# A change to a kernel

A Trainium2 kernel in raw Bass. Each change is traced through the code before it is run; then its result is given, and at the end why.

## The inputs

From the reference program:

~~~python
D_MODEL = 1024
BATCH = 1
SEQ = 1024
DEPTH = 2
DEC_BATCH = 8
DEC_SEQ = 8
PAST_LEN = 8192
PAGE_SIZE = 128
N_MIXERS = 2
N_POOL_LAYERS = (DEPTH + 1) // 2
N_GLA_LAYERS = DEPTH // 2
EXPAND = 2
D_INNER = EXPAND * D_MODEL
POOL_WINDOWS = (2, 4, 8, 16)
N_POOL_GROUPS = len(POOL_WINDOWS)
POOL_GROUP = D_INNER // N_POOL_GROUPS
POOL_BUF = max(POOL_WINDOWS) - 1
GLA_HEADS = 4
GLA_DK = D_MODEL // 2
GLA_DV = D_INNER
GLA_HK = GLA_DK // GLA_HEADS
GLA_HV = GLA_DV // GLA_HEADS
GLA_RANK = 16
GLA_GATE_NORM = 16.0
GLA_CHUNK = 32
GLA_IN = 2 * GLA_DK + 2 * GLA_DV + GLA_RANK
EPS = 1e-6
F32 = jnp.float32
kernel_name = 'hybrid_pool_gla_adaln_step'
_drawn_inputs = setup_inputs
def setup_inputs(seed: int = 0) -> dict:
    key = jax.random.key(seed)
    ks = jax.random.split(key, 20)
    nrm = lambda k, s, sc: jax.random.normal(k, s, F32) * sc
    return {
        'x_prompt': nrm(ks[0], (BATCH, SEQ, D_MODEL), 1.0),
        'x_sample': nrm(ks[1], (DEC_BATCH, DEC_SEQ, D_MODEL), 1.0),
        'c_prompt': nrm(ks[2], (BATCH, D_MODEL), 1.0),
        'c_sample': nrm(ks[3], (DEC_BATCH, D_MODEL), 1.0),
        'state_pool': nrm(ks[4], (N_POOL_LAYERS, DEC_BATCH, POOL_BUF, D_INNER), 1.0),
        'state_gla': nrm(ks[5], (N_GLA_LAYERS, DEC_BATCH, GLA_HEADS, GLA_HK, GLA_HV), 1.0),
        'ada_w': nrm(ks[6], (DEPTH, D_MODEL, 3 * D_MODEL), 0.5 * D_MODEL ** -0.5),
        'ada_b': nrm(ks[7], (DEPTH, 3 * D_MODEL), 0.02),
        'norm_g': 1.0 + nrm(ks[8], (DEPTH, D_MODEL), 0.02),
        'pool_w_in': nrm(ks[9], (N_POOL_LAYERS, D_MODEL, 2 * D_INNER), D_MODEL ** -0.5),
        'pool_w_grp': nrm(ks[10], (N_POOL_LAYERS, N_POOL_GROUPS, POOL_GROUP, POOL_GROUP), POOL_GROUP ** -0.5),
        'pool_scale': 1.0 + nrm(ks[11], (N_POOL_LAYERS, D_INNER), 0.02),
        'pool_w_out': nrm(ks[12], (N_POOL_LAYERS, D_INNER, D_MODEL), D_INNER ** -0.5),
        'gla_w_in': nrm(ks[13], (N_GLA_LAYERS, D_MODEL, GLA_IN), D_MODEL ** -0.5),
        'gla_w_gate_up': nrm(ks[14], (N_GLA_LAYERS, GLA_RANK, GLA_DK), GLA_RANK ** -0.5),
        'gla_b_gate': nrm(ks[15], (N_GLA_LAYERS, GLA_DK), 0.1),
        'gla_norm_g': 1.0 + nrm(ks[16], (N_GLA_LAYERS, GLA_DV), 0.02),
        'gla_w_out': nrm(ks[17], (N_GLA_LAYERS, GLA_DV, D_MODEL), GLA_DV ** -0.5),
        'final_g': 1.0 + nrm(ks[18], (D_MODEL,), 0.02),
    }
def setup_inputs(seed=0):
    import zlib
    import numpy as np
    out = dict(_drawn_inputs(seed))
    spreads = {}
    factors = {'pool_scale': 8.0, 'gla_norm_g': 8.0, 'final_g': 2.896}
    for name, (base, spread) in spreads.items():
        noise = np.random.default_rng([zlib.crc32(name.encode()), seed]).standard_normal(out[name].shape)
        drawn = base * np.exp(spread * noise) if base else spread * noise
        out[name] = __import__('jax').numpy.asarray(drawn.astype(out[name].dtype))
    for name, factor in factors.items():
        out[name] = (out[name] * factor).astype(out[name].dtype)
    return out
~~~

## The kernel

This version passes the check below. Parts that the changes do not touch are left out, as marked.

~~~python
import concourse.bass as bass
from concourse import mybir
from contextlib import ExitStack
P = 128
D = 1024
DI = 2048
KD = D // P
NG = 4
GW = DI // NG
KG = GW // P
TP = 1024
NB = 8
TS = 8
NS = NB * TS
T = TP + NS
BUF = 15
SEG = BUF + TS
WE = BUF + TP + NB * SEG
SE0 = BUF + TP
RANK = 16
CH = 32
SUP = 4 * CH
# ... lines 23 to 28 stand in the diff
NVEC = 108
POOL_PLAN = [("U0", 1, "0"), ("U1", 1, "1"), ("U2", 1, "0"), ("U3", 1, "1"), ("Z0", 1, "0"),
             ("G01", 1, "10"), ("G23", 1, "10"), ("Z1", 1, "1"), ("Z2", 1, "0"), ("Z3", 1, "1"),
             ("O01", 1, "01"), ("O23", 1, "01"), ("O45", 1, "01"), ("O67", 1, "01")]
GLA_PLAN = [("Q", 1, "0"), ("K", 1, "1"), ("LG", 0, "0"), ("V0", 1, "1"), ("V1", 1, "0"), ("VT0", 0, "1"),
            ("V2", 1, "0"), ("VT1", 0, "1"), ("V3", 1, "0"), ("VT2", 0, "1"), ("VT3", 0, "1"),
            ("Z0", 1, "0"), ("Z1", 1, "0"), ("Z2", 1, "0"), ("ATT", 0, "1"), ("Z3", 1, "0"), ("NRM", 0, "1"),
            ("O01", 1, "01"), ("O23", 1, "01"), ("O45", 1, "01"), ("O67", 1, "01")]
FILL_START, FILL_STEP = 7, 2
MINIS = 11
class Plan:
    def __init__(self, rows):
        self.unit, self.slot, self.names, self.after = {}, {}, [], []
        self.set, self.place, self.in_set = [], [], [0, 0]
        for name, slots, sets in rows:
            self.unit[name] = len(self.set)
            for c in sets:
                self.set.append(int(c))
                self.place.append(self.in_set[int(c)])
                self.in_set[int(c)] += 1
            if slots:
                self.slot[name] = len(self.names)
                self.names.append(name)
                self.after.append(len(self.set))
        self.units, self.slots = len(self.set), len(self.names)
def trunk(nc, x_prompt, x_sample, c_prompt, c_sample, state_pool, state_gla, ada_w, ada_b, norm_g,
          pool_w_in, pool_w_grp, pool_scale, pool_w_out, gla_w_in, gla_w_gate_up, gla_b_gate,
          gla_norm_g, gla_w_out, final_g, y_prompt, y_sample, new_pool_prompt, new_gla_prompt,
          new_pool_sample, new_gla_sample):
    f32, f32r, i8 = mybir.dt.float32, mybir.dt.float32r, mybir.dt.int8
    ACT, ALU = mybir.ActivationFunctionType, mybir.AluOpType
    ds = bass.ds
    PP, GP = Plan(POOL_PLAN), Plan(GLA_PLAN)
    ctx = ExitStack()
    with ctx:
        def sb(name, shape, dt=f32, stack=ctx):
            return stack.enter_context(nc.sbuf_tensor(name, shape, dt))
        ident = sb("ident", [P, P])
# ... lines 67 to 76 stand in the diff
        gs_tmp = sb("gs_tmp", [P, NS])
        xT = sb("xT", [P, KD, T])
        oT = sb("oT", [P, KG, T])
        stage = sb("stage", [P, 2, 1024])
        w_hi = sb("w_hi", [P, 2, 1024], f32r)
        w_lo = sb("w_lo", [P, 2, 1024], f32r)
        G = sb("G", [P, WE + 1])
        PQ = sb("PQ", [P, 2 * (T + NS) + 364])
        SZ = sb("SZ", [P, T])
        early = ExitStack()
        ada_stage = sb("ada_stage", [P, KD, P], stack=early)
# ... lines 88 to 97 stand in the diff
        w_gl_hi = sb("w_gl_hi", [P, KD, RANK], f32r, stack=low_rank)
        w_gl_lo = sb("w_gl_lo", [P, KD, RANK], f32r, stack=low_rank)
        low_rank.close()
        S = sb("S", [P, GW])
        qd = sb("qd", [P, SUP])
        qs = sb("qs", [P, SUP])
        ks = sb("ks", [P, SUP])
        ksT = sb("ksT", [P, 2, P])
        att = sb("att", [P, 2, SUP])
        att_s = sb("att_s", [P, NS])
        att_hl = sb("att_hl", [P, 2, NS], f32r)
        ksm = sb("ksm", [P, 2, P], f32r)
# ... lines 110 to 115 stand in the diff
        start.close()
        end = ExitStack()
        y_rows = sb("y_rows", [P, NSUP + 1, D], stack=end)
        g_rows = sb("g_rows", [P, D], stack=end)
        squares = sb("squares", [P, D], stack=end)
        y_sum = sb("y_sum", [P, NSUP + 1], stack=end)
        y_rms = sb("y_rms", [P, NSUP + 1], stack=end)
        end.close()
        h_hi = sb("h_hi", [P, KD, T], f32r)
        h_lo = sb("h_lo", [P, KD, T], f32r)
        heads = ExitStack()
        qT = sb("qT", [P, T], stack=heads)
        kT = sb("kT", [P, T], stack=heads)
        L = sb("L", [P, T], stack=heads)
        Kp = sb("Kp", [P, 4, SUP], stack=heads)
        qd_s = sb("qd_s", [P, NS], stack=heads)
        ki_s = sb("ki_s", [P, NS], stack=heads)
        ks_s = sb("ks_s", [P, NS], stack=heads)
        ksT_s = sb("ksT_s", [P, P], stack=heads)
        v = sb("v", [P, NSUP, GW], stack=heads)
        v_s = sb("v_s", [P, GW], f32r, stack=heads)
        heads.close()
        start = ExitStack()
        ada0_gate = sb("ada0_gate", [P, 2, KD, 512], stack=start)
        start.close()
        between = ExitStack()
        sq_all = sb("sq_all", [P, KD, T], stack=between)
        between.close()
        a_hi = sb("a_hi", [P, KG, T], f32r)
        a_lo = sb("a_lo", [P, KG, T], f32r)
        s1 = PQ[:, 0:WE]
        s2 = PQ[:, 1300:1300 + WE]
        vT = [PQ[:, 0:T + NS], PQ[:, T + NS:2 * (T + NS)]]
        szT = [PQ[:, 0:T], PQ[:, T:2 * T], SZ[:], PQ[:, 0:T]]
        scaled = [SZ[:], PQ[:, T:2 * T]]
        sqo = [G[:, i * GW:(i + 1) * GW] for i in range(2)]
        rms_diag = G[:, 0:T]
        rms_row = G[:, 0:T]
        sqx = [PQ[:, i * 364:(i + 1) * 364] for i in range(4)]
        ht = [PQ[:, (4 + i) * 364:(5 + i) * 364] for i in range(2)]
        hto = [PQ[:, 6 * 364:7 * 364], G[:, KD * NS:KD * NS + 364]]
        hs = G[:, 0:KD * NS].rearrange("p (k t) -> p k t", k=KD)
        xrow = [G[:, 0:D], PQ[:, 0:D], PQ[:, 1300:1300 + D], SZ[:, 0:D], stage[:, 0, :]] + \
               [oT[:, i, 0:D] for i in range(KG)]
# ... lines 160 to 166 stand in the diff
        ps = [psA, psB]
        psX = ctx.enter_context(nc.psum_tensor("psX", [P, 2, 512], f32))
        X = [psX[:, i, :] for i in range(2)]
        ps_y = [psA[:, 0:2, :], psB[:, 0:2, :], psX[:, :, :]]
        def sem(name):
            return ctx.enter_context(nc.semaphore(name))
        c_loaded, vec_loaded, consts_ready = sem("c_loaded"), sem("vec_loaded"), sem("consts_ready")
        x_loaded = [sem(f"x_loaded{i}") for i in range(NSUP + 1)]
        ada0_loaded = [sem(f"ada0_loaded{i}") for i in range(6)]
        cT_done, vT_done, cs_ready, vec_ready = sem("cT_done"), sem("vecT_done"), sem("cs_ready"), sem("vec_ready")
        xT_done, xT_ready = sem("xT_done"), sem("xT_ready")
        mod_done, mod_ready, gate_ready = sem("mod_done"), sem("mod_ready"), sem("gate_ready")
        mod_rows_done, mod_rows_out = sem("mod_rows_done"), sem("mod_rows_out")
        sq_last_ready = sem("sq_last_ready")
        sq_ready, ss_done, std_ready, rstd_ready = sem("sq_ready"), sem("ss_done"), sem("std_ready"), sem("rstd_ready")
        ht_ready, hhi_ready, h_ready, hs_ready, hshi_ready = (sem("ht_ready"), sem("hhi_ready"), sem("h_ready"),
                                                              sem("hs_ready"), sem("hshi_ready"))
        hfull_ready, h_odd_ready = sem("hfull_ready"), sem("h_odd_ready")
        x_final = sem("x_final")
# ... lines 186 to 198 left out
        ada_loaded, mini_done, mini_free = sem("ada_loaded"), sem("mini_done"), sem("mini_free")
# ... lines 200 to 231 left out
        def split_slot(lay, plan, eng, g, j):
# ... lines 233 to 235 left out
            nc.scalar.activation(w_hi[:, j % 2, :], stage[:, j % 2, :], ACT.Copy).then_inc(lay.hi_done, 1)
# ... lines 237 to 242 left out
        def root(act, r, t):
            n0, w = NT[t]
            act.wait_ge(ss_done, 24 * r + 8 * t + 8)
            nc.scalar.activation(rstd[:, n0:n0 + w], ps[1][:, t, 0:w], ACT.Sqrt, bias=eps[:, 0:1],
                                 scale=1.0 / D).then_inc(std_ready, 1)
# ... lines 248 to 264 left out
        def norm_sums(pe, r):
            i = 0
            for t, (n0, w) in enumerate(NT):
                for k in range(KD):
# ... lines 269 to 272 left out
                    src = sq_all[:, k, n0:n0 + w] if r else sqx[i % 4][:, 0:w]
                    nc.tensor.matmul(ps[1][:, t, 0:w], ones[:], src, start=(k == 0),
# ... lines 275 to 283 left out
        def h_vector(dve, r, mod, before):
# ... lines 285 to 299 left out
            for i in range(0, 24, 2):
                if i in before:
                    before[i]()
                if i == 16:
                    a_s = mod[:, 8:16, 1:NC_].unsqueeze(3).broadcast_to([P, KD, NB, TS])
                    sh_s = mod[:, 0:8, 1:NC_].unsqueeze(3).broadcast_to([P, KD, NB, TS])
                    r_s = rstd[:, TP:T].rearrange("p (b t) -> p b t", b=NB).unsqueeze(1).broadcast_to([P, KD, NB, TS])
# ... lines 307 to 328 left out
        def h_scalar(act, r, mod, before):
            for i, (t, k) in enumerate(h_order[r]):
# ... lines 331 to 334 left out
                src = (hto if k % 2 else ht)[(i // 2) % 2][:, 0:w]
                nc.scalar.activation(h_hi[:, k, n0:n0 + w], src, ACT.Identity,
                                     bias=mod[:, k, 0:1]).then_inc(hhi_ready, 1)
                if k % 2:
                    act.wait_ge(hhi_ready, 24 * r + i + 1)
                    nc.scalar.activation(src, src, ACT.Identity, bias=mod[:, k, 0:1]).then_inc(hfull_ready, 1)
            act.wait_ge(hs_ready, 3 * r + 3)
            nc.scalar.activation(h_hi[:, :, TP:T], hs, ACT.Copy).then_inc(hshi_ready, 1)
        def mod_finish(dve, r, mod, k0, k1):
            g_b = vecT[:, V_NG + 8 * r + k0:V_NG + 8 * r + k1].unsqueeze(2).broadcast_to([P, k1 - k0, NC_])
# ... lines 345 to 382 left out
        def add_branch(dve, lay, plan, g, name, mod, chain):
            for half in range(2):
                m = int(name[1]) + half
                u = plan.unit[name] + half
                src = ps[plan.set[u]]
                dve.wait_ge(lay.unit_done, units(plan, g, u + 1))
                nc.vector.tensor_tensor(gs_tmp[:].rearrange("p (b t) -> p b t", b=NB),
                                        src[:, 2, N2P:N2P + NS].rearrange("p (b t) -> p b t", b=NB),
                                        mod[:, 16 + m, 1:NC_].unsqueeze(2).broadcast_to([P, NB, TS]),
                                        ALU.mult).then_inc(chain_v, 1)
                chain[0] += 1
                for t, n0, _, w in token_parts():
                    last = nc.vector.scalar_tensor_tensor(
                        out=xT[:, m, n0:n0 + w], in0=src[:, t, 0:w], scalar=mod[:, 16 + m, 0:1],
# ... lines 397 to 402 left out
        def gate_tile(dve, lay, plan, g, i, chain):
            u = plan.unit[f"Z{i}"]
            dve.wait_ge(lay.evac[plan.set[u]], evacs(plan, g, u))
            nc.vector.tensor_tensor(oT[:, i, :], oT[:, i, :], SZ[:], ALU.mult).then_inc(chain_v, 1)
            chain[0] += 1
            dve.wait_ge(chain_v, chain[0])
            nc.vector.tensor_copy(a_hi[:, i, :], oT[:, i, :]).then_inc(chain_v, 1)
            chain[0] += 1
            dve.wait_ge(chain_v, chain[0])
            nc.vector.tensor_tensor(a_lo[:, i, :], oT[:, i, :], a_hi[:, i, :].bitcast(f32),
                                    ALU.subtract).then_inc(lay.act_ready, 1)
            dve.wait_ge(lay.act_ready, g * KG + i + 1)
        def add_head(dve, g, name, chain):
            for half in range(2):
                m = int(name[1]) + half
                u = GP.unit[name] + half
                src, row = ps[GP.set[u]], scaled[half]
                dve.wait_ge(L1.unit_done, units(GP, g, u + 1))
                nc.vector.tensor_tensor(row[:, TP:T].rearrange("p (b t) -> p b t", b=NB),
                                        src[:, 2, N2P:N2P + NS].rearrange("p (b t) -> p b t", b=NB),
                                        mods[1][:, 16 + m, 1:NC_].unsqueeze(2).broadcast_to([P, NB, TS]),
                                        ALU.mult).then_inc(chain_v, 1)
                chain[0] += 1
                for t, n0, _, w in token_parts():
                    last = nc.vector.scalar_tensor_tensor(
                        out=row[:, n0:n0 + w], in0=src[:, t, 0:w], scalar=mods[1][:, 16 + m, 0:1],
# ... lines 429 to 435 left out
        def silu_out(act, lay, plan, g, i):
# ... lines 437 to 440 left out
            for t, (n0, w) in enumerate(NT):
                last = nc.scalar.activation(SZ[:, n0:n0 + w], ps[plan.set[u]][:, t, 0:w], ACT.Silu)
# ... lines 443 to 452 left out
        def _(sp):
            sp.dma_start(c_rows[0:1, :], c_prompt).then_inc(c_loaded, 16)
            sp.dma_start(c_rows[1:NC_, :], c_sample).then_inc(c_loaded, 16)
            for lo, src in ((V_ADAB, ada_b.rearrange("l (m p) -> (l m) p", p=P)),
# ... lines 457 to 461 left out
                sp.dma_start(vec_rows[lo:lo + src.shape[0], :], src).then_inc(vec_loaded, 16)
            for s in range(NSUP + 1):
                n = P if s < NSUP else NS
                src = x_prompt[0, s * P:(s + 1) * P, :] if s < NSUP else x_sample.rearrange("b t n -> (b t) n")
                sp.dma_start(xrow[s][0:n, :], src).then_inc(x_loaded[s], 16)
# ... lines 467 to 469 left out
            sp.dma_start(new_pool_sample[0, :, 0:BUF - TS, :], state_pool[0, :, TS:BUF, :]).then_inc(copied, 16)
            with sp.Fori(0, NG) as g:
                def load(j):
# ... lines 473 to 476 left out
                    if name[0] in "UZ":
                        src = w_in0[:, :, ds(g * GW + (DI if name[0] == "Z" else 0) + i * P, P)]
                        dst = dst.rearrange("p (k n) -> p k n", k=KD)
                    else:
                        src = (w_grp if name[0] == "G" else w_out0)[:, ds(g * KG, KG), i * P:(i + 2) * P]
                        dst = dst.rearrange("p (k n) -> p k n", k=KG)
                    sp.dma_start(dst, src).then_inc(L0.w_loaded[j % 2], 16)
                def load_ada(a, minis):
                    wait_apart(sp, mini_done, g * MINIS + minis + 1)
                    sp.dma_start(ada_stage[:], ada_v[1][:, :, ds(g * 6 * P + a * P, P)]).then_inc(ada_loaded, 16)
# ... lines 487 to 505 left out
            with sp.Fori(0, NG) as g:
# ... lines 507 to 519 left out
                def load(j):
# ... lines 521 to 523 left out
                    if name[0] == "O":
                        i = int(name[1])
                        src = w_out1[:, ds(g * KG, KG), i * P:(i + 2) * P]
                        dst = dst.rearrange("p (k n) -> p k n", k=KG)
                    else:
# ... lines 529 to 531 left out
                        src = w_in1[:, :, ds(col, P)]
                        dst = dst.rearrange("p (k n) -> p k n", k=KD)
                    sp.dma_start(dst, src).then_inc(L1.w_loaded[j % 2], 16)
# ... lines 535 to 552 left out
            sp.dma_start(g_rows[:], final_g.unsqueeze(0).broadcast_to([P, D])).then_inc(g_rows_loaded, 16)
            for i in range(4):
                sp.wait_ge(s0_stored[i], 16 * (1 + 2 * NG))
            sp.wait_ge(S_stored, 16 * (1 + NG))
            for s in range(NSUP + 1):
                n = P if s < NSUP else NS
                sp.wait_ge(y_evac, s + 1)
                dst = y_prompt[0, s * P:(s + 1) * P, :] if s < NSUP else y_sample.rearrange("b t n -> (b t) n")
                sp.dma_start(dst, y_rows[0:n, s, :]).then_inc(y_stored, 16)
            sp.wait_ge(y_stored, 16 * (NSUP + 1))
            sp.wait_ge(copied, 16)
        @block.gpsimd
        def _(pool):
            n = 0
            def link(ins):
                nonlocal n
                n += 1
                ins.then_inc(chain_p, 1)
                pool.wait_ge(chain_p, n)
            link(pool.memset(ident[:], 0.0))
            link(pool.affine_select(out=ident[:], in_=ident[:], compare_op=ALU.not_equal, fill=1.0, base=0,
                                    pattern=[[-1, P]], channel_multiplier=1))
            link(pool.memset(ones[:], 1.0))
# ... lines 576 to 585 stand in the diff
            for h in range(2):
                cs3 = causal_two[:, h, :].rearrange("p (b t) -> p b t", b=NB)
                link(pool.memset(cs3, 1.0))
                link(pool.affine_select(out=cs3, in_=cs3, compare_op=ALU.is_ge, fill=0.0, base=-NS * h,
                                        pattern=[[-TS, NB], [0, TS]], channel_multiplier=1))
                link(pool.affine_select(out=cs3, in_=cs3, compare_op=ALU.is_ge, fill=0.0, base=NS * h,
                                        pattern=[[TS, NB], [1, TS]], channel_multiplier=-1))
            link(pool.tensor_tensor(causal_two[:, 0, :], causal_two[:, 0, :], causal_two[:, 1, :], ALU.add))
            link(pool.tensor_copy(causal_s[:], causal_two[:, 0, :]))
            link(pool.memset(win_on[:], 0.0))
            for k in range(3):
                link(pool.memset(win_on[:, k + 1:NG, k:k + 1], 1.0))
            for g in range(NG):
                w = 2 << g
                link(pool.memset(win_inv[:, g:g + 1], 1.0 / w))
                link(pool.memset(cnt_inv[:, g, :], 1.0 / w))
# ... lines 602 to 607 stand in the diff
            h_pool(pool, 0)
            with pool.Fori(0, NG) as g:
                for j in range(PP.slots):
                    lo_slots(L0, PP, pool, g, j)
            n0, w = NT[2]
            pool.wait_ge(x_final, 1)
            for k in range(KD):
                pool.tensor_tensor(sq_all[:, k, n0:n0 + w], xT[:, k, n0:n0 + w], xT[:, k, n0:n0 + w],
                                   ALU.mult).then_inc(sq_last_ready, 1)
            pool.wait_ge(wgl_hi, 1)
            pool.tensor_tensor(w_gl_lo[:], w_gl[:], w_gl_hi[:].bitcast(f32), ALU.subtract).then_inc(wgl_lo, 1)
            pool.sem_inc(L1.lo_done, 2)
            h_pool(pool, 1)
            pool.sem_clear(chain_p)
            with pool.Fori(0, NG) as g:
                for j in range(GP.slot["Z1"] + 1):
                    lo_slots(L1, GP, pool, g, j)
                wait_apart(pool, L1.unit_done, units(GP, g, GP.unit["V0"] + 1))
                pool.memset(Kp[:], 0.0).then_inc(kp_zero, 1)
                def scale_kp(s):
# ... lines 628 to 635 left out
                    pool.wait_ge(osq_ready, g * (NSUP + 1) + s + 1)
                    pool.tensor_tensor(q[:, 0:2 * n], q[:, 0:2 * n], q[:, 2 * n:4 * n], ALU.add).then_inc(chain_p, 1)
                    pool.wait_ge(chain_p, s + 1)
                    pool.tensor_tensor(q[:, 0:n], q[:, 0:n], q[:, n:2 * n], ALU.add).then_inc(osum_ready, 1)
                scale_kp(0)
                scale_kp(1)
                for s in range(NSUP + 1):
                    if s + 2 < NSUP:
                        scale_kp(s + 2)
                    if s == 1:
                        lo_slots(L1, GP, pool, g, GP.slot["Z2"])
                    if s == 5:
                        lo_slots(L1, GP, pool, g, GP.slot["Z3"])
                    if s == NSUP:
                        lo_slots(L1, GP, pool, g, GP.slot["O01"])
                    square_sum(s)
                for j in range(GP.slot["O23"], GP.slots):
                    lo_slots(L1, GP, pool, g, j)
                pool.sem_clear(chain_p)
# ... lines 655 to 661 stand in the diff
                n = P if s < NSUP else NS
                act.wait_ge(xT_done, s + 1)
                nc.scalar.activation(xT[:, :, s * P:s * P + n],
                                     ps[s % 2][:, 0:2, :].rearrange("p a (k t) -> p (a k) t", k=4)[:, :, 0:n],
                                     ACT.Copy).then_inc(xT_ready, 1)
# ... lines 667 to 673 stand in the diff
                rows_out(3)
                act.wait_ge(mod_ready, 2)
            rows_out(0)
            rows_out(1)
            act.wait_ge(mod_ready, 1)
            h_scalar(act, 0, mods[0], {12: upper_rows, 20: lambda: rows_out(4)})
            rows_out(5)
            act.sem_inc(mini_free, 1)
            act.sem_inc(hist_evac, 1)
            act.sem_inc(tail_stored[0], 32)
            act.sem_inc(tail_stored[1], 32)
            with act.Fori(0, NG) as g:
                def u_out(i):
                    u = PP.unit[f"U{i}"]
                    act.wait_ge(L0.unit_done, units(PP, g, u + 1))
                    act.wait_ge(pooled, g * KG + i + 1)
                    act.wait_ge(hist_T, g * KG + i + 3)
                    seg = G[:, SE0:SE0 + NB * SEG].rearrange("p (b r) -> p b r", b=NB)
                    nc.scalar.activation(seg[:, :, 0:BUF], X[0][:, 0:NB * BUF].rearrange("p (b r) -> p b r", b=NB),
                                         ACT.Copy).then_inc(hist_evac, 1)
                    for t, n0, _, w in token_parts():
                        nc.scalar.activation(G[:, BUF + n0:BUF + n0 + w], ps[PP.set[u]][:, t, 0:w], ACT.Copy)
                    smp = ps[PP.set[u]][:, 2, N2P:N2P + NS]
                    nc.scalar.activation(seg[:, :, BUF:SEG], smp.rearrange("p (b t) -> p b t", b=NB), ACT.Copy)
                    act.wait_ge(mini_done, g * MINIS + (1 + i) + 1)
                    nc.scalar.activation(tail[:, 0:NS], smp, ACT.Copy)
                    nc.scalar.activation(tail[:, NS:NS + BUF], ps[PP.set[u]][:, 2, N2P - BUF:N2P], ACT.Copy)\
                        .then_inc(L0.evac[PP.set[u]], 1)
                def ada_row(a, mini):
# ... lines 703 to 709 stand in the diff
                        X[1][:, 2 * P:2 * P + NC_], ACT.Identity, bias=vecT[:, ds(g * 6 + (V_ADAB + 24 + a), 1)])
                def tail_store(i):
                    act.wait_ge(mini_done, g * MINIS + (1 + i) + 2)
                    if i == 0:
                        ada_out(0)
                    act.wait_ge(tail_stored[i % 2], g * 64 + (i // 2) * 32 + 32)
                    nc.scalar.activation(tail_out[:, i % 2, :], X[1][0:NS + BUF, 0:P], ACT.Copy).then_inc(mini_free, 1)
                    act.wait_ge(mini_free, g * MINIS + (1 + i) + 2)
                    act.dma_start(new_pool_sample[0, :, BUF - TS:BUF, ds(g * GW + i * P, P)],
                                  tail_out[0:NS, i % 2, :]).then_inc(tail_stored[i % 2], 16)
                    act.dma_start(new_pool_prompt[0, 0, :, ds(g * GW + i * P, P)],
                                  tail_out[NS:NS + BUF, i % 2, :]).then_inc(tail_stored[i % 2], 16)
                split_slot(L0, PP, act, g, 0)
                split_slot(L0, PP, act, g, 1)
                def last_ada():
                    act.wait_ge(mini_done, g * MINIS + MINIS + 1)
                    ada_out(5).then_inc(mini_free, 1)
                extra = {0: lambda: ada_row(0, 0), 1: lambda: tail_store(0), 2: lambda: tail_store(1),
                         3: lambda: tail_store(2), 4: lambda: tail_store(3), 5: lambda: ada_row(1, 5),
# ... lines 729 to 744 left out
            nc.scalar.activation(w_gl_hi[:], w_gl[:], ACT.Copy).then_inc(wgl_hi, 1)
            act.wait_ge(mod_ready, 3)
            h_scalar(act, 1, mods[1], {2: lambda: root(act, 1, 1), 10: lambda: root(act, 1, 2)})
            with act.Fori(0, NG) as g:
                def copy_out(name, dst, scale=1.0, wait=None):
# ... lines 750 to 753 left out
                    for t, (n0, w) in enumerate(NT):
                        last = nc.scalar.activation(dst[:, n0:n0 + w], ps[GP.set[u]][:, t, 0:w], ACT.Copy, scale=scale)
                    if name[0] == "V":
                        last = nc.scalar.activation(dst[:, T:T + NS], ps[GP.set[u]][:, 2, N2P:N2P + NS], ACT.Copy)
# ... lines 758 to 786 left out
                nc.scalar.activation(dec[:, NSUP:NSUP + NB], L[:, TP + TS - 1:T:TS], ACT.Exp).then_inc(dec_ready, 1)
# ... lines 788 to 811 left out
                def ksT_out(s):
# ... lines 813 to 815 left out
                    nc.scalar.activation(ksT[:, s % 2, :], ps[1][:, 1, 0:P], ACT.Copy).then_inc(ksT_ready, 1)
                def o_out(s):
                    if s < NSUP:
                        act.wait_ge(o_done, g * NSUP + s + 1)
                        src, c = ps[1][:, 0, :], slice(s * SUP, (s + 1) * SUP)
                    else:
                        act.wait_ge(smp_o_done, g + 1)
                        src, c = X[1][:, 256:512], slice(TP, T)
                    if s >= 2:
                        act.wait_ge(oms_done, g * (NSUP + 1) + s - 1)
                    nc.scalar.activation(sqo[s % 2][:, 0:src.shape[1]], src, ACT.Square).then_inc(osq_ready, 1)
                    nc.scalar.activation(oT[:, :, c], src.rearrange("p (e t) -> p e t", e=KG), ACT.Copy)\
                        .then_inc(o_evac if s < NSUP else smp_o_evac, 1)
                def gate_in(i):
# ... lines 830 to 833 left out
                    for t, (n0, w) in enumerate(NT):
                        last = nc.scalar.activation(szT[i][:, n0:n0 + w], ps[GP.set[u]][:, t, 0:w], ACT.Silu)
                    last.then_inc(L1.evac[GP.set[u]], 1)
                def high(i):
                    act.wait_ge(gated, g * KG + i + 1)
                    nc.scalar.activation(a_hi[:, i, :], oT[:, i, :], ACT.Copy).then_inc(gated_hi, 1)
# ... lines 840 to 842 left out
                nc.scalar.activation(ksT_s[:], ps[1][:, 1, 0:P], ACT.Copy).then_inc(smp_ksT, 1)
# ... lines 844 to 861 left out
                nc.scalar.activation(rms_cols[:, 0:NSUP], X[1][:, 0:NSUP], ACT.Sqrt, bias=eps[:, 0:1],
                                     scale=1.0 / GW)
                nc.scalar.activation(rms_cols[0:NS, NSUP:NSUP + 1], X[1][0:NS, NSUP:NSUP + 1], ACT.Sqrt,
# ... lines 865 to 873 left out
                for t, (n0, w) in enumerate(NT):
                    last = nc.scalar.activation(rms_row[:, n0:n0 + w], ps[GP.set[u]][:, t, 0:w], ACT.Copy)
# ... lines 876 to 879 left out
            for s in range(NSUP + 1):
# ... lines 881 to 887 left out
                nc.scalar.activation(y_rms[0:n, s:s + 1], y_sum[0:n, s:s + 1], ACT.Sqrt, bias=eps[0:n, 0:1],
                                     scale=1.0 / D).then_inc(y_root, 1)
        @block.vector
        def _(dve):
            chain = [0]
            def link(ins):
                chain[0] += 1
                ins.then_inc(chain_v, 1)
                dve.wait_ge(chain_v, chain[0])
# ... lines 897 to 902 left out
            def mod_part(part, half, m):
                bias = vecT[:, V_ADAB + m:V_ADAB + m + 4].unsqueeze(2).broadcast_to([P, 4, NC_])
                c = half * 4 * NC_
                return nc.vector.tensor_tensor(mods[0][:, m:m + 4, :],
                                               ps[0][:, part, c:c + 4 * NC_].rearrange("p (m c) -> p m c", c=NC_),
# ... lines 908 to 925 left out
            with dve.Fori(0, NG) as g:
                chain[0] = 0
                def pool_tile(i):
# ... lines 929 to 931 left out
                    src, dst, have = s1, s2, 1
                    for k in range(3):
                        sh = 2 << k
                        lo = have + sh
                        link(nc.vector.scalar_tensor_tensor(
                            out=dst[:, lo:WE], in0=src[:, lo - sh:WE - sh],
                            scalar=win_on[:].rearrange("p g k -> p (g k)")[:, ds(g * 3 + k, 1)],
                            in1=src[:, lo:WE], op0=ALU.mult, op1=ALU.add))
                        src, dst, have = dst, src, lo
                    diff = s1[:, 0:T]
                    inv = win_inv[:, ds(g, 1)]
                    nc.vector.scalar_tensor_tensor(out=diff[:, 0:TP], in0=src[:, BUF:BUF + TP], scalar=inv,
                                                   in1=G[:, BUF:BUF + TP], op0=ALU.mult, op1=ALU.subtract)
                    seg = src[:, SE0:SE0 + NB * SEG].rearrange("p (b r) -> p b r", b=NB)[:, :, BUF:SEG]
# ... lines 946 to 948 left out
                    link(nc.vector.tensor_tensor(diff[:, 0:16], src[:, BUF:BUF + 16],
# ... lines 950 to 959 left out
                for m in range(KG):
                    u = PP.unit["G01"] + m
                    dve.wait_ge(L0.unit_done, units(PP, g, u + 1))
                    for t, (n0, w) in enumerate(NT):
                        last = nc.vector.tensor_scalar(oT[:, m, n0:n0 + w], ps[PP.set[u]][:, t, 0:w],
# ... lines 965 to 973 left out
            dve.wait_ge(mini_free, 1 + MINIS * NG)
# ... lines 975 to 988 left out
            with dve.Fori(0, NG) as g:
# ... lines 990 to 994 left out
                for s in range(NSUP):
                    c = slice(s * SUP, (s + 1) * SUP)
                    nc.vector.tensor_tensor_scan(L[:, c], ones[:, 0:SUP], L[:, c], 0.0, ALU.mult, ALU.add)
                for b in range(NB):
                    c = slice(TP + b * TS, TP + (b + 1) * TS)
                    last = nc.vector.tensor_tensor_scan(L[:, c], ones[:, 0:TS], L[:, c], 0.0, ALU.mult, ALU.add)
# ... lines 1001 to 1020 left out
                def scale_qk(s):
                    c = slice(s * SUP, (s + 1) * SUP)
# ... lines 1023 to 1029 left out
                def att_out(s):
# ... lines 1031 to 1033 left out
                    nc.vector.copy_predicated(att[:, s % 2, :], causal[:], X[0][:, 0:P])\
# ... lines 1035 to 1057 left out
                def gate_product(i):
                    u = GP.unit[f"Z{i}"]
                    dve.wait_ge(L1.evac[0], evacs(GP, g, u))
                    nc.vector.scalar_tensor_tensor(out=oT[:, i, :], in0=oT[:, i, :],
                                                   scalar=vecT[:, ds(g * KG + (V_GN + i), 1)], in1=szT[i],
                                                   op0=ALU.mult, op1=ALU.mult).then_inc(gated, 1)
                def low(i):
# ... lines 1065 to 1071 left out
                    nc.vector.tensor_tensor(a_lo[:, i, :], oT[:, i, :], a_hi[:, i, :].bitcast(f32),
# ... lines 1073 to 1076 left out
                l_end = L[:, TP + TS - 1:T:TS].unsqueeze(2).broadcast_to([P, NB, TS])
# ... lines 1078 to 1089 left out
                link(nc.vector.copy_predicated(att_s[:], causal_s[:], X[0][:, 0:NS]))
# ... lines 1091 to 1120 left out
                nc.vector.tensor_tensor(rms_diag[:, 0:TP].rearrange("p (s t) -> p s t", s=NSUP),
                                        ident[:].unsqueeze(1).broadcast_to([P, NSUP, P]),
                                        rms_cols[:, 0:NSUP].unsqueeze(2).broadcast_to([P, NSUP, P]), ALU.mult)
                nc.vector.tensor_scalar(rms_diag[0:NS, TP:T], ident[0:NS, 0:NS], rms_cols[0:NS, NSUP:NSUP + 1], None,
# ... lines 1125 to 1148 left out
        def _(pe):
            pe.wait_ge(consts_ready, 1)
            pe.wait_ge(c_loaded, 32)
            for k in range(KD):
                last = nc.tensor.transpose(X[0][:, k * NC_:(k + 1) * NC_], c_rows[:, k * P:(k + 1) * P],
                                           ident[0:NC_, 0:NC_])
            last.then_inc(cT_done, 1)
            pe.wait_ge(vec_loaded, 16 * 6)
            nc.tensor.transpose(X[1][:, 0:NVEC], vec_rows, ident[0:NVEC, 0:NVEC]).then_inc(vT_done, 1)
            pe.wait_ge(vT_done, 1)
            pe.sem_inc(mini_done, 1)
            pe.sem_inc(hist_T, 2)
            for s in range(NSUP + 1):
                n = P if s < NSUP else NS
                pe.wait_ge(x_loaded[s], 16)
                if s >= 2:
                    pe.wait_ge(xT_ready, s - 1)
                for k in range(KD):
                    last = nc.tensor.transpose(ps[s % 2][:, k // 4, (k % 4) * P:(k % 4) * P + n],
                                               xrow[s][0:n, k * P:(k + 1) * P], ident[0:n, 0:n])
                last.then_inc(xT_done, 1)
            pe.wait_ge(cs_ready, 1)
            pe.wait_ge(vec_ready, 1)
            pe.wait_ge(xT_ready, NSUP + 1)
            norm_sums(pe, 0)
            def mod_turn(i):
# ... lines 1175 to 1183 stand in the diff
                if i >= 2:
# ... lines 1185 to 1192 stand in the diff
                    mod_turn(i).then_inc(mod_done, 1)
            h_wait(pe, 0)
            pe.wait_ge(gate_ready, 1)
            pe.sem_inc(L0.unit_done, 3)
            def start_sets(lay):
                pe.sem_inc(lay.evac[0], 1)
                pe.sem_inc(lay.evac[1], 1)
            start_sets(L0)
            with pe.Fori(0, NG) as g:
                def hist_mini(i):
                    pe.wait_ge(hist_evac, g * KG + i + 1)
                    pe.wait_ge(hist_loaded[i % 2], g * 32 + (i // 2) * 16 + 16)
# ... lines 1205 to 1219 stand in the diff
                    wait_apart(pe, L0.evac[PP.set[u]], evacs(PP, g, u))
                    wait_apart(pe, mini_free, g * MINIS + (1 + i) + 1)
                    if i == 0:
                        ada_turn()
                    nc.tensor.transpose(X[1][0:NS + BUF, 0:P], tail[:], ident[:]).then_inc(mini_done, 1)
                for name in PP.names:
                    if name[0] == "U":
                        hist_mini(int(name[1]))
                    if name[0] in "UZ":
                        project(pe, L0, PP, g, name)
                    elif name[0] == "G":
                        project_inner(pe, L0, PP, g, name, diff_ready)
                    else:
                        project_inner(pe, L0, PP, g, name, L0.act_ready)
                    j = PP.slot[name]
                    if j == 0:
                        ada_mini(0, 0)
                    if 1 <= j <= 4:
                        tail_mini(j - 1)
                    if 5 <= j <= 9:
                        ada_mini(j - 4, j)
                    if j == 10:
                        wait_apart(pe, mini_free, g * MINIS + MINIS)
# ... lines 1243 to 1256 left out
            with pe.Fori(0, NG) as g:
                def v_transpose(i):
                    u = GP.unit[f"VT{i}"]
                    src = GP.unit[f"V{i}"]
                    set_ready(pe, L1, GP, g, u)
                    pe.wait_ge(L1.evac[GP.set[src]], evacs(GP, g, src))
                    for s in range(NSUP + 1):
                        last = nc.tensor.transpose(ps[GP.set[u]][:, s // 4, (s % 4) * P:(s % 4 + 1) * P],
                                                   vT[i % 2][:, s * P:(s + 1) * P], ident[:])
# ... lines 1266 to 1276 left out
                def fill(n):
# ... lines 1278 to 1287 left out
                def scores(s):
# ... lines 1289 to 1294 left out
                    for b in range(4):
                        last = nc.tensor.matmul(X[0][:, b * CH:(b + 1) * CH], Kp[:, b, :], qd[:, b * CH:(b + 1) * CH],
                                                start=True, stop=True)
                    last.then_inc(att_done, 1)
                def key_rows(s):
# ... lines 1300 to 1304 left out
                    nc.tensor.transpose(ps[1][:, 1, 0:P], ks[:], ident[:]).then_inc(kT_done, 1)
# ... lines 1306 to 1327 left out
                def sample_scores():
                    set_ready(pe, L1, GP, g, GP.unit["ATT"])
                    pe.wait_ge(smp_ready, g + 1)
                    for half in (slice(0, NS), slice(NS, P)):
                        last = nc.tensor.matmul(X[0][half, 0:NS], ki_s[:], qd_s[:], start=True, stop=True)
                    last.then_inc(smp_att, 1)
                    for half in (slice(0, NS), slice(NS, P)):
                        last = nc.tensor.matmul(ps[1][half, 1, 0:P], ks_s[:], ident[:], start=True, stop=True)
                    last.then_inc(smp_kT, 1)
                def sample_intra():
                    pe.wait_ge(smp_attr, g + 1)
                    for e in range(KG):
                        for part in range(2):
                            nc.tensor.matmul(X[1][:, 256 + e * NS:256 + (e + 1) * NS], v_s[:, e * P:(e + 1) * P],
                                             att_hl[:, part, :], start=(e == 0 and part == 0), stop=False,
                                             skip_group_check=True)
                def sample(b):
                    pe.wait_ge(s0_loaded[b % 4], g * 32 + (b // 4) * 16 + 16)
                    for e in range(KG):
                        c = 256 + e * NS + b * TS
                        last = nc.tensor.matmul(X[1][:, c:c + TS], v[:, b, e * P:(e + 1) * P],
                                                qd_s[:, b * TS:(b + 1) * TS], start=False,
# ... lines 1350 to 1360 left out
                def mean_square(s):
                    pe.wait_ge(osum_ready, g * (NSUP + 1) + s + 1)
                    nc.tensor.matmul(X[1][:, s:s + 1], sqo[s % 2][:, 0:P], ones[:, 0:1], start=False,
# ... lines 1364 to 1374 left out
                fill(3)
                v_transpose(3)
                fill(1)
                sample_scores()
                fill(1)
# ... lines 1380 to 1382 left out
                fill(FILL_START - 5)
                for s in range(NSUP + 2):
                    if s <= NSUP:
                        fill(1)
# ... lines 1387 to 1389 left out
                    if s < NSUP:
                        output(s)
                        update(s)
                        fill(FILL_STEP - 1)
# ... lines 1394 to 1417 left out
            for s in range(NSUP + 1):
# ... lines 1419 to 1421 left out
                for k in range(KD):
                    last = nc.tensor.transpose(ps_y[s % 3][0:n, k // 4, (k % 4) * P:(k % 4 + 1) * P],
                                               xT[:, k, s * P:s * P + n], ident[:])
# ... lines 1425 to 1428 left out
_OUTS = [("y_prompt", (1, TP, D)), ("y_sample", (NB, TS, D)), ("new_pool_prompt", (1, 1, BUF, DI)),
# ... lines 1430 to 1447 left out
~~~

## The check

Each version is built for the chip and then run in the instruction-level simulator with its race detector on. The run must end, and the outputs must be finite and agree with the reference within bounds. A version can fail by a data race, a semaphore race, a deadlock, NaN or inf, wrong values, a read of memory that it has not written, or a refusal by the build. The simulator fills memory that was never written with NaN and refuses most reads of bytes that still belong to an earlier tile.

## Change 1, to the kernel above

~~~diff
--- before.py
+++ after.py
@@ -23,6 +23,7 @@
 NSUP = TP // SUP
 EPS = 1e-6
 NC_ = 1 + NB
+CG = 32
 NT = [(0, 364), (364, 362), (726, 362)]
 N2P = TP - NT[2][0]
 V_ADAB, V_NG, V_PS, V_BG, V_GN, V_FG = 0, 48, 64, 80, 84, 100
@@ -67,10 +68,9 @@
         ones = sb("ones", [P, P])
         causal = sb("causal", [P, P], i8)
         causal_s = sb("causal_s", [P, NS], i8)
-        seq_two = sb("seq_two", [P, 2, NB])
         seq_rows = sb("seq_rows", [P, NB])
         vecT = sb("vecT", [P, NVEC])
-        csT = sb("csT", [P, KD, NC_])
+        csT = sb("csT", [P, KD * NC_ + CG - NC_])
         mod1 = sb("mod1", [P, 24, NC_])
         cnt_inv = sb("cnt_inv", [P, NG, 16])
         eps = sb("eps", [P, 1])
@@ -88,10 +88,11 @@
         hist = sb("hist", [NB * BUF, 2, P], stack=early)
         tail_out = sb("tail_out", [NS + BUF, 2, P], stack=early)
         tail = sb("tail", [P, NS + BUF], stack=early)
-        mod_row = sb("mod_row", [NC_, P], stack=early)
+        mod_row = sb("mod_row", [P, P], stack=early)
         mods = [sb("mod0", [P, 24, NC_], stack=early), mod1]
         win_on = sb("win_on", [P, NG, 3], stack=early)
         win_inv = sb("win_inv", [P, NG], stack=early)
+        sel = sb("sel", [P, NC_], stack=early)
         early.close()
         low_rank = ExitStack()
         w_gl = sb("w_gl", [P, KD, RANK], stack=low_rank)
@@ -110,6 +111,7 @@
         dec = sb("dec", [P, NSUP + NB])
         rms_cols = sb("rms_cols", [P, NSUP + 1])
         w_up = sb("w_up", [P, P])
+        sb("line_pad", [P, 8])
         start = ExitStack()
         ada0_parts = sb("ada0", [P, 4, KG * T], stack=start)
         ada0 = [ada0_parts[:, i, 0:KD * 512].rearrange("p (k n) -> p k n", k=KD) for i in (0, 2, 1, 3)]
@@ -160,7 +162,7 @@
         rstd = SZ
         vec_rows = ada_stage[0:NVEC, 0, :]
         c_rows = stage[0:NC_, 1, :]
-        mod_rows = oT[0:NC_].rearrange("p k t -> p (k t)")[:, 0:3 * D]
+        mod_rows = oT[:].rearrange("p k t -> p (k t)")[:, 0:3 * D]
         glT = PQ[:, 2 * (T + NS):2 * (T + NS) + NT[0][1]]
         psA = ctx.enter_context(nc.psum_tensor("psA", [P, 3, 512], f32))
         psB = ctx.enter_context(nc.psum_tensor("psB", [P, 3, 512], f32))
@@ -576,10 +578,11 @@
             link(pool.memset(causal[:], 1))
             link(pool.affine_select(out=causal[:], in_=causal[:], compare_op=ALU.is_ge, fill=0, base=0,
                                     pattern=[[1, P]], channel_multiplier=-1))
-            link(pool.memset(seq_two[:], 1.0))
-            link(pool.affine_select(out=seq_two[:], in_=seq_two[:], compare_op=ALU.is_ge, fill=0.0, base=0,
+            seq_two = mod1[:].rearrange("p m c -> p (m c)")[:, 2 * NS:2 * NS + 2 * NB].rearrange("p (h b) -> p h b", h=2)
+            link(pool.memset(seq_two, 1.0))
+            link(pool.affine_select(out=seq_two, in_=seq_two, compare_op=ALU.is_ge, fill=0.0, base=0,
                                     pattern=[[-NS, 2], [-TS, NB]], channel_multiplier=1))
-            link(pool.affine_select(out=seq_two[:], in_=seq_two[:], compare_op=ALU.is_ge, fill=0.0, base=TS - 1,
+            link(pool.affine_select(out=seq_two, in_=seq_two, compare_op=ALU.is_ge, fill=0.0, base=TS - 1,
                                     pattern=[[NS, 2], [TS, NB]], channel_multiplier=-1))
             link(pool.tensor_tensor(seq_rows[:], seq_two[:, 0, :], seq_two[:, 1, :], ALU.add))
             causal_two = mod1[:].rearrange("p m c -> p (m c)")[:, 0:2 * NS].rearrange("p (h c) -> p h c", h=2)
@@ -602,6 +605,11 @@
                 for t in range(w - 1):
                     link(pool.memset(cnt_inv[:, g, t:t + 1], 1.0 / (t + 1)))
             link(pool.memset(eps[:], EPS))
+            link(pool.memset(csT[:], 0.0))
+            link(pool.memset(sel[:], 0.0))
+            for j in range(4):
+                link(pool.affine_select(out=sel[:], in_=sel[:], compare_op=ALU.not_equal, fill=1.0, base=-CG * j,
+                                        pattern=[[-1, NC_]], channel_multiplier=1))
             pool.memset(gs_tmp[:], 0.0).then_inc(consts_ready, 1)
             pool.wait_ge(xT_done, NSUP + 1)
             pool.sem_inc(L0.lo_done, 2)
@@ -655,7 +663,7 @@
         @block.scalar
         def _(act):
             act.wait_ge(cT_done, 1)
-            nc.scalar.activation(csT[:].rearrange("p k c -> p (k c)"), X[0][:, 0:KD * NC_], ACT.Silu).then_inc(cs_ready, 1)
+            nc.scalar.activation(csT[:, 0:KD * NC_], X[0][:, 0:KD * NC_], ACT.Silu).then_inc(cs_ready, 1)
             act.wait_ge(vT_done, 1)
             nc.scalar.activation(vecT[:], X[1][:, 0:NVEC], ACT.Copy).then_inc(vec_ready, 1)
             for s in range(NSUP + 1):
@@ -667,7 +675,7 @@
             squares_first(act)
             def rows_out(i):
                 act.wait_ge(mod_rows_done, i + 1)
-                nc.scalar.activation(mod_rows[:, i * 512:(i + 1) * 512], X[i % 2][0:NC_, :], ACT.Copy)\
+                nc.scalar.activation(mod_rows[:, i * 512:(i + 1) * 512], X[i % 2], ACT.Copy)\
                     .then_inc(mod_rows_out, 1)
             def upper_rows():
                 rows_out(2)
@@ -703,7 +711,7 @@
                     act.wait_ge(mini_done, g * MINIS + mini + 2)
                     if mini >= 6:
                         ada_out(a - 1)
-                    nc.scalar.activation(mod_row[:], X[1][0:NC_, P:2 * P], ACT.Copy).then_inc(mini_free, 1)
+                    nc.scalar.activation(mod_row[:], X[1][:, P:2 * P], ACT.Copy).then_inc(mini_free, 1)
                 def ada_out(a):
                     return nc.scalar.activation(
                         mods[1][:].rearrange("p m c -> p (m c)")[:, ds(g * 6 * NC_ + a * NC_, NC_)],
@@ -1175,9 +1183,9 @@
                 pe.wait_ge(mod_rows_out, i + 1)
                 for m in range(4):
                     c = (4 * (i % 2) + m) * NC_
-                    last = nc.tensor.transpose(ps[0][:, i // 2, c:c + NC_],
-                                               mod_rows[:, i * 512 + m * P:i * 512 + (m + 1) * P],
-                                               ident[0:NC_, 0:NC_])
+                    last = nc.tensor.matmul(ps[0][:, i // 2, c:c + NC_],
+                                            mod_rows[:, i * 512 + m * P:i * 512 + (m + 1) * P], sel[:],
+                                            start=True, stop=True)
                 return last
             for i in range(6):
                 pe.wait_ge(ada0_loaded[i], 16)
@@ -1185,8 +1193,9 @@
                     pe.wait_ge(mod_rows_out, i - 1)
                 src = ada0[i] if i < 4 else ada0_gate[:, i - 4]
                 for k in range(KD):
-                    last = nc.tensor.matmul(X[i % 2][0:NC_, :], csT[:, k, :], src[:, k, :], start=(k == 0),
-                                            stop=(k == KD - 1))
+                    rows = slice(CG * (k % 4), CG * (k % 4) + CG)
+                    last = nc.tensor.matmul(X[i % 2][rows, :], csT[:, k * NC_:k * NC_ + CG], src[:, k, :], start=(k < 4),
+                                            stop=(k >= 4))
                 last.then_inc(mod_rows_done, 1)
                 if i % 2:
                     mod_turn(i - 1)
@@ -1205,15 +1214,16 @@
                     nc.tensor.transpose(X[0][:, 0:NB * BUF], hist[:, i % 2, :], ident[0:NB * BUF, 0:NB * BUF])\
                         .then_inc(hist_T, 1)
                 def ada_turn():
-                    return nc.tensor.transpose(X[1][:, 2 * P:2 * P + NC_], mod_row[:], ident[0:NC_, 0:NC_])
+                    return nc.tensor.matmul(X[1][:, 2 * P:2 * P + NC_], mod_row[:], sel[:], start=True, stop=True)
                 def ada_mini(a, mini):
                     wait_apart(pe, mini_free, g * MINIS + mini + 1)
                     if mini >= 6:
                         ada_turn()
                     pe.wait_ge(ada_loaded, g * 96 + a * 16 + 16)
                     for k in range(KD):
-                        last = nc.tensor.matmul(X[1][0:NC_, P:2 * P], csT[:, k, :], ada_stage[:, k, :], start=(k == 0),
-                                                stop=(k == KD - 1))
+                        rows = slice(CG * (k % 4), CG * (k % 4) + CG)
+                        last = nc.tensor.matmul(X[1][rows, P:2 * P], csT[:, k * NC_:k * NC_ + CG], ada_stage[:, k, :], start=(k < 4),
+                                                stop=(k >= 4))
                     last.then_inc(mini_done, 1)
                 def tail_mini(i):
                     u = PP.unit[f"U{i}"]
~~~

### Trace

1. Hunks in order.
 - `CG = 32` is added.
 - `seq_two` loses its own tensor. `csT` goes from `[P, 8, 9]` to `[P, 72 + 23]`, that is 95 columns.
 - `mod_row` goes from 9 partitions to 128. `sel` `[P, 9]` joins the `early` stack.
 - `line_pad` `[P, 8]` is added after `w_up`.
 - `mod_rows` views all partitions of `oT`.
 - Pool builds `seq_two` inside `mod1`, zeroes `csT` and builds `sel`.
 - ScalarE writes `csT[:, 0:72]`, `rows_out` copies all of `X[i % 2]`, and `ada_row` copies all of `X[1][:, P:2 * P]`.
 - On PE, the turns become matmuls against `sel`, and the row products are spread over four 32-row bands.

2. Is the arithmetic right? For k, `rows = slice(CG * (k % 4), CG * (k % 4) + CG)`. So k=0 and 4 use rows 0:32, k=1 and 5 use 32:64, and k=3 and 7 use 96:128. The stationary operand is `csT[:, 9k:9k+32]`: 0:32 at k=0, 27:59 at k=3, 63:95 at k=7, which ends exactly at 95. The first 9 columns are chunk k, so row 32j+c holds c's partial sum over k=j and k=j+4. Rows 32j+9 to 32j+31 hold finite by-products of other chunks or zeros.
 `sel` is filled where p - 32j - c = 0, for j=0..3, and each later `affine_select` keeps earlier ones through `in_=sel[:]`. The turn gives out[m, c] = sum over p of row[p, m]·sel[p, c], the sum of the four bands for c. Junk rows meet zero weights. The result is the former product.

3. Are the accumulation flags right? `start=(k < 4)` is true once per band and `stop=(k >= 4)` once per band. Four groups are open at once in one bank. By the Trainium skill's PSUM page, a first matmul clears bits over the bank times the written quadrants, and groups in different quadrants of one bank are independent. Each band is exactly one quadrant, so k=1 does not clear band 0's bits, and k=4 adds. On the quadrant rule there is no overlap to refuse.

4. Are the operands legal? M=32, K=128, N=512 or 128, fp32 into PSUM, one bank. Output starts are 0, 32, 64 and 96, which the TensorE page allows as column tile positions. `sel` matmuls have K=128, M=128, N=9, both operands starting at partition 0. Different column tiles may share a bank, and matmuls complete in program order, so `last.then_inc` on k=7 covers all bands.

5. Who writes `csT` before the first read? Pool's `link(pool.memset(csT[:], 0.0))` waits for its own completion, and `consts_ready` follows. PE waits `consts_ready`, then increments `cT_done`; ScalarE waits `cT_done` before writing 0:72. PE waits `cs_ready` before the products. Pool, PE and ScalarE are in one chain, and columns 72:95 are zero. Closed.

6. Is `sel` complete when read? Its five instructions are each linked, ahead of `consts_ready`. PE waits that at its start. Closed.

7. Does `seq_two` in `mod1` clash with `causal_two`? It takes columns 128:144 of 216; `causal_two` takes 0:128. All pool steps are linked, and `seq_rows` is formed before `causal_two` begins. `mod1` is next written by `ada_out` in the layer-0 loop, long after `consts_ready`. Closed.

8. `mod_rows` now covers all partitions of `oT`. `xrow[5..8]` sit in `oT`. ScalarE passes `act.wait_ge(xT_done, s + 1)` up to s=8 before `rows_out`, so PE has read every row. PE's turns wait `mod_rows_out, i + 1`. All 128 rows of `X[i % 2]` have been written by the four bands, so the wide copy reads nothing unwritten. For i=2, PE waits `mod_rows_out, i - 1` = 1 before reusing `X[0]`; for i=5 it waits 4. Closed.

9. `mod_turn` writes `ps[0][:, i // 2, c:c + 9]` with start and stop both set. Each later start clears bits in the bank but not data, and no group there accumulates. c runs 0 to 63, ending at 72. The same bytes as the former transposes are written.

10. The layer-0 minis. Initially `mini_done` is 1 and `mini_free` is 1. g=0: `ada_mini(0, 0)` waits 1, `mini_done` becomes 2; ScalarE waits 0+0+2, copies, `mini_free` 2. `tail_mini(0)` waits 2, turns `mod_row`, transposes, `mini_done` 3; `tail_store(0)` waits 3, does `ada_out(0)`, copies, `mini_free` 3. `ada_mini(2, 6)` waits 7: 1 + row 0 + four tails + row 1 = 7. At j == 10 the wait is 11, and at g=3 it is 44. No count changes.
 Could clearing all four quadrants of `X[1]` destroy a live group? Tail and turn outputs there are single matmuls or transposes, and clearing spares data. Could PE write bank `X[1]` while ScalarE reads it? Every mini waits the `mini_free` that the last read of the previous mini raises. Closed.

11. `mod_row`, now all 128 partitions: fully written by `ada_row` from the fully written `X[1][:, P:2 * P]`, read by PE after `mini_free`, rewritten after the `mini_done` that follows the turn. Closed.

12. What lies over `sel`? In `early`, padding to 32 bytes: 4096 + 1024 + 1024 + 320 + 512 + 864 + 64 + 32 = 7936, so `sel` is near 7936 to 7972. Over it: `S` to `ksm` take 7424, `dec` 64, `rms_cols` 64, so `w_up` is 7552 to 8064. `ada0` begins above that, so start-up weights do not reach `sel`. `w_up` does overlap `sel`; its load is left out. It also overlaps the gate columns of `mod0` (7552 to 7840), which `add_branch` reads through O67. A load ordered after that read is ordered after O67's `unit_done`, later on PE than the j == 10 turn. `mod_row` overlaps only `ksm`, written in layer 1. No unordered pair is printed.

13. Does it fit? Early constants through `gs_tmp` are 3488 with padding. Adding `xT` 34816, `oT` 17408, stage and weights 24576, `G` 4896, `PQ` 10688, `SZ` 4352, the persistent group 8096, `h_hi` and `h_lo` 69632, `a_hi` and `a_lo` 34816 gives 212768. The SBUF page leaves 224 - 16, about 208 KiB. With 64-byte padding the sum is about 212928. `heads` also takes 34816. It fits, narrowly.

14. Added pool links raise `chain_p` along with `n`, and `sem_clear` later resets it; `h_pool`'s lines are left out.

15. The forecast is a pass. The riskiest access is the interleaved banded product in one bank, closed by `start=(k < 4)` being one start per quadrant. The remaining risks are the check's view of four open groups and the few spare bytes.

Verdict before the run: it passes the check (chance of passing: 82 in 100).

### Result

The version passed the check. It also gave the right result on a Trainium2 chip.

## Why change 1 passed

A near version read memory that it had not written, or went out of bounds:

~~~text
RuntimeError: Attempt to read data for sbuf tensor csT (id: 33) accessed memory that's potentially conflicting with
  - ada0 (line 66, 
~~~

From that version to this one:

~~~diff
--- before.py
+++ after.py
@@ -69,7 +69,7 @@
         causal = sb("causal", [P, P], i8)
         causal_s = sb("causal_s", [P, NS], i8)
-        seq_two = sb("seq_two", [P, 2, NB])
         seq_rows = sb("seq_rows", [P, NB])
         vecT = sb("vecT", [P, NVEC])
+        csT = sb("csT", [P, KD * NC_ + CG - NC_])
         mod1 = sb("mod1", [P, 24, NC_])
         cnt_inv = sb("cnt_inv", [P, NG, 16])
@@ -93,5 +93,4 @@
         win_on = sb("win_on", [P, NG, 3], stack=early)
         win_inv = sb("win_inv", [P, NG], stack=early)
-        csT = sb("csT", [P, KD * NC_ + CG - NC_], stack=early)
         sel = sb("sel", [P, NC_], stack=early)
         early.close()
@@ -580,8 +579,9 @@
             link(pool.affine_select(out=causal[:], in_=causal[:], compare_op=ALU.is_ge, fill=0, base=0,
                                     pattern=[[1, P]], channel_multiplier=-1))
-            link(pool.memset(seq_two[:], 1.0))
-            link(pool.affine_select(out=seq_two[:], in_=seq_two[:], compare_op=ALU.is_ge, fill=0.0, base=0,
+            seq_two = mod1[:].rearrange("p m c -> p (m c)")[:, 2 * NS:2 * NS + 2 * NB].rearrange("p (h b) -> p h b", h=2)
+            link(pool.memset(seq_two, 1.0))
+            link(pool.affine_select(out=seq_two, in_=seq_two, compare_op=ALU.is_ge, fill=0.0, base=0,
                                     pattern=[[-NS, 2], [-TS, NB]], channel_multiplier=1))
-            link(pool.affine_select(out=seq_two[:], in_=seq_two[:], compare_op=ALU.is_ge, fill=0.0, base=TS - 1,
+            link(pool.affine_select(out=seq_two, in_=seq_two, compare_op=ALU.is_ge, fill=0.0, base=TS - 1,
                                     pattern=[[NS, 2], [TS, NB]], channel_multiplier=-1))
             link(pool.tensor_tensor(seq_rows[:], seq_two[:, 0, :], seq_two[:, 1, :], ALU.add))
~~~

The place most likely to break is the address of `csT`. PE reads it in every start-up product, with `src = ada0[i] if i < 4 else ada0_gate[:, i - 4]` beside it, so `csT` must not share bytes with `ada0`. It also serves the layer-0 minis.

This version declares `csT` among the lasting tensors, before `gs_tmp`, so nothing later is laid over it.

The near version put it in `early`, which is closed before `S` is declared. Padding to 32 bytes, the `early` tensors up to `win_inv` take 7936 bytes, so `csT` lay at about 7936 to 8320. The lasting tensors from `S` to `line_pad` take 8096, and `ada0` starts there. The two shared about 224 bytes while both were live, which is what the message names: a read of `csT` "potentially conflicting with" `ada0`.

With `csT` gone, `sel` ends near 7972, below `ada0`. Dropping the separate `seq_two` gives back 64 of the 96 bytes by which `csT` grew.

The rule comes from the code's stack layout and the message: tensors sharing an address may not be live together. The banded accumulation holds by the Trainium skill's PSUM page, since each 32-row band is one quadrant with its own start.

The trace in hindsight. Step 12 decided most: `sel` at 7936 to 7972 lies below `ada0`, and the recount agrees. Step 5 settled who writes `csT` but never weighed its place outside `early`, which is what the near run shows to matter.

The sum of 212768 in step 13 and the counts in step 10 also recount.

The pass settles the four open groups of step 3, and that the kernel fits. The padding in steps 12 and 13 is assumed. Step 12 on the load of `w_up`, and step 14 on `chain_p`, rested on left-out lines; the pass raises no fault there, and the chip's right result supports it.

To carry over. When a widened or new tensor is placed in a stack that closes early, add up the padded offsets and compare its end with the start of each later tensor that is live at the same time, here `ada0`.
